# A change to a kernel

A Trainium2 kernel in Tile. Each change is traced through the code before it is run; then its result is given, and at the end why.

## The inputs

From the reference program:

~~~python
D_MODEL = 2048
BATCH = 1
SEQ = 256
DEPTH = 2
N_MIXERS = 2
N_HEADS = 8
HEAD_DIM_QK = 128
HEAD_DIM_V = 256
Q_BLOCK = 128
D_RNN = D_MODEL
N_RNN_BLOCKS = 8
RNN_BLOCK = D_RNN // N_RNN_BLOCKS
CONV_WIDTH = 4
RG_C = 8.0
D_FF = 4 * D_MODEL
D_PLE = 256
N_ATTN = (DEPTH + 1) // 2
N_REC = DEPTH // 2
EPS = 1e-6
kernel_name = 'hybrid_diffattn_rglru_sqrelu_ple'
_drawn_inputs = setup_inputs
def setup_inputs(seed: int = 0) -> dict:
    key = jax.random.key(seed)
    ks = jax.random.split(key, 32)
    f32 = jnp.float32
    D, H, DK, DV = D_MODEL, N_HEADS, HEAD_DIM_QK, HEAD_DIM_V
    def nrm(k, shape, scale):
        return jax.random.normal(k, shape, f32) * scale
    def gain(k, shape):
        return 1.0 + 0.05 * jax.random.normal(k, shape, f32)
    a_c = jax.random.uniform(ks[20], (N_REC, D_RNN), f32, 0.9, 0.999)
    s = a_c ** (1.0 / RG_C)
    lam_rec = jnp.log(s) - jnp.log1p(-s)
    return {
        'x': jax.random.normal(ks[0], (BATCH, SEQ, D), f32),
        'p': jax.random.normal(ks[1], (DEPTH, BATCH, SEQ, D_PLE), f32),
        'g_mix': gain(ks[2], (DEPTH, D)),
        'g_mlp': gain(ks[3], (DEPTH, D)),
        'g_ple': gain(ks[4], (DEPTH, D)),
        'w_qkv': nrm(ks[5], (N_ATTN, D, 4 * H * DK + H * DV), D ** -0.5),
        'g_q': gain(ks[6], (N_ATTN, DK)),
        'g_k': gain(ks[7], (N_ATTN, DK)),
        'lam_q1': nrm(ks[8], (N_ATTN, DK), 0.1),
        'lam_k1': nrm(ks[9], (N_ATTN, DK), 0.1),
        'lam_q2': nrm(ks[10], (N_ATTN, DK), 0.1),
        'lam_k2': nrm(ks[11], (N_ATTN, DK), 0.1),
        'g_sub': gain(ks[12], (N_ATTN, DV)),
        'w_o_attn': nrm(ks[13], (N_ATTN, H * DV, D), (H * DV) ** -0.5),
        'w_in_rec': nrm(ks[14], (N_REC, D, 2 * D_RNN), D ** -0.5),
        'conv_w': nrm(ks[15], (N_REC, CONV_WIDTH, D_RNN), CONV_WIDTH ** -0.5),
        'conv_b': nrm(ks[16], (N_REC, D_RNN), 0.01),
        'w_gate_a': nrm(ks[17], (N_REC, N_RNN_BLOCKS, RNN_BLOCK, RNN_BLOCK), RNN_BLOCK ** -0.5),
        'b_gate_a': nrm(ks[18], (N_REC, D_RNN), 0.01),
        'w_gate_x': nrm(ks[19], (N_REC, N_RNN_BLOCKS, RNN_BLOCK, RNN_BLOCK), RNN_BLOCK ** -0.5),
        'b_gate_x': nrm(ks[21], (N_REC, D_RNN), 0.01),
        'lam_rec': lam_rec,
        'w_o_rec': nrm(ks[22], (N_REC, D_RNN, D), D_RNN ** -0.5),
        'w_up': nrm(ks[23], (DEPTH, D, D_FF), D ** -0.5),
        'w_down': nrm(ks[24], (DEPTH, D_FF, D), D_FF ** -0.5),
        'w_ple_proj': nrm(ks[25], (DEPTH, D_PLE, D), D_PLE ** -0.5),
        'w_ple_gate': nrm(ks[26], (DEPTH, D, D), D ** -0.5),
    }
def setup_inputs(seed=0):
    import zlib
    import numpy as np
    out = dict(_drawn_inputs(seed))
    spreads = {}
    factors = {'g_ple': 7.817, 'conv_b': 4.552, 'b_gate_a': 64.0, 'b_gate_x': 30.094}
    for name, (base, spread) in spreads.items():
        noise = np.random.default_rng([zlib.crc32(name.encode()), seed]).standard_normal(out[name].shape)
        drawn = base * np.exp(spread * noise) if base else spread * noise
        out[name] = __import__('jax').numpy.asarray(drawn.astype(out[name].dtype))
    for name, factor in factors.items():
        out[name] = (out[name] * factor).astype(out[name].dtype)
    return out
~~~

## The kernel

This version passes the check below. Parts that the changes do not touch are left out, as marked.

~~~python
import math
from contextlib import ExitStack
import concourse.bass as bass
import concourse.tile as tile
from concourse import mybir
from concourse.masks import make_identity
from concourse._compat import with_exitstack
F32 = mybir.dt.float32
F32R = mybir.dt.float32r
AF = mybir.ActivationFunctionType
ALU = mybir.AluOpType
AX = mybir.AxisListType
ENG = mybir.EngineType
PSUM = bass.MemoryType.PSUM
P = 128
D = 2048
SEQ = 256
NT = SEQ // P
NH = 8
DK = 128
DV = 256
DFF = 4 * D
DPLE = 256
NB = 512
EPS = 1e-6
KT_D = D // P
KC = 4
SK = 2
W_RAW = 3
W_SPLIT = 4
GW_AT = 2
GELU_C = math.sqrt(2.0 / math.pi)
NEG = -3.0e38
# ... lines 34 to 40 stand in the diff
class Sub:
    own, blocks, form = None, None, None
    def __init__(self, chunk, k0):
        self.chunk, self.k0, self.hi, self.lo = chunk, k0, None, None
class Group:
    def __init__(self, w, k0, nk, n0, lhs, evict, flip=False):
        self.lhs, self.evict, self.nk, self.flip, self.subs, self.pre = lhs, evict, nk, flip, [], {}
        for c in range(0, nk, KC):
            n = min(KC, nk - c)
            r0 = (k0 + c) * P
            src = w[r0 : r0 + n * P, n0 : n0 + NB].rearrange("(c p) n -> p c n", p=P)
            ch = Chunk(src, n)
# ... lines 53 to 62 stand in the diff
        self.seven, self.hi, self.lo = seven, hi, lo
    def lhs(self, kt, t):
        return self.form(kt // 2, ((X11, X12), (X21, X22))[t][kt % 2])
    def form(self, j, f):
# ... lines 67 to 90 stand in the diff
                    s.blocks, s.form = bl, i
                    self.subs.append(s)
                    self.what.append((b, i, None))
            else:
                for n in range(2):
                    for j in range(BT // SK):
# ... lines 97 to 107 stand in the diff
    def products(self, i, s):
        b, form, nj = self.what[i]
        x, out = self.hid[b], []
        if nj is None:
            _, f, k = FORMS[form]
            for j in range(2):
                out.append((k,) + x.form(j, f) + (s.hi[:, j], s.lo[:, j]))
        else:
            n, j = nj
            for t in range(NT):
                for kk in range(SK):
                    out.append((self.plain(n)[t],) + x.lhs(2 * j + kk, t) + (s.hi[:, kk], s.lo[:, kk]))
        res = []
        for n, o in enumerate(out):
            k = o[0]
            same = [m for m, q in enumerate(out) if q[0] == k]
            res.append(o + (self.first[k] == i and n == same[0], self.last[k] == i and n == same[-1]))
        return res
@with_exitstack
def trunk_kernel(ctx: ExitStack, tc, a, out):
    nc = tc.nc
    cp = ctx.enter_context(tc.tile_pool(name="cp", bufs=1))
    wraw = ctx.enter_context(tc.tile_pool(name="wraw", bufs=W_RAW))
    wsp = ctx.enter_context(tc.tile_pool(name="wsp", bufs=W_SPLIT))
# ... lines 132 to 138 stand in the diff
        return wk.tile(shape, dtype, tag="t2", name="t2", bufs=3)
    def t1(shape, dtype=F32):
        return wk.tile(shape, dtype, tag="t1", name="t1", bufs=3)
    def big(shape, dtype=F32):
        return wk.tile(shape, dtype, tag="big", name="big", bufs=4)
    sm = ctx.enter_context(tc.tile_pool(name="sm", bufs=4))
    ps_acc = ctx.enter_context(tc.tile_pool(name="ps_acc", bufs=6, space=PSUM))
    ps_tp = ctx.enter_context(tc.tile_pool(name="ps_tp", bufs=2, space=PSUM))
    def psum(shape):
        return ps_acc.tile(shape, F32, tag="acc", name="acc")
    x = a["x"][0]
    p = a["p"]
    o_v = out[0].rearrange("(t p) d -> p t d", p=P)
    state = {"tick": 0}
    pending = []
    def defer(delay, fn):
        pending.append((state["tick"] + delay, len(pending), fn))
# ... lines 156 to 176 left out
    def load_rows(rows, names, queue=nc.gpsimd):
        at = 0
        for nm in names:
            v = vec_rows(a[nm]) if nm != "conv_w" else vec_rows(a[nm][0])
            queue.dma_start(rows[at : at + v.shape[0]], v)
            at += v.shape[0]
        return at
    def columns(rows, cols):
        n = cols.shape[1]
        tp = ps_tp.tile([P, NB], F32, name="tp")
        nc.tensor.transpose(tp[:, :n], rows[:n], ident[:n, :n])
        nc.vector.tensor_copy(cols, tp[:, :n])
    G_MIX, G_MLP, G_PLE = 0, 32, 64
# ... lines 190 to 194 left out
    warm = sm.tile([P, 8], F32, name="warm", bufs=1)
# ... lines 196 to 219 left out
        for i, nm in enumerate(("lam_q1", "lam_k1", "lam_q2", "lam_k2")):
# ... lines 221 to 240 left out
    def softplus_setup():
        def t(nm):
            return sm.tile([P, 16], F32, name=nm, bufs=1)
        neg, ab, u, s, s2, acc, ser = (t("sf" + c) for c in "nausqce")
# ... lines 245 to 251 left out
        nc.vector.tensor_scalar(acc, s2, 1.0 / 19, 1.0 / 17, op0=ALU.mult, op1=ALU.add)
        for d in (15, 13, 11, 9, 7, 5, 3, 1):
            nc.vector.tensor_tensor(acc, acc, s2, op=ALU.mult)
            nc.vector.tensor_scalar_add(acc, acc, 1.0 / d)
        nc.vector.scalar_tensor_tensor(ser, in0=acc, scalar=2.0, in1=s, op0=ALU.mult, op1=ALU.mult)
        nc.vector.scalar_tensor_tensor(ser, in0=neg, scalar=0.0, in1=ser, op0=ALU.max, op1=ALU.add)
        nc.vector.tensor_scalar_mul(sp8, ser, 8.0)
        nc.vector.tensor_scalar_mul(nsp8, ser, -8.0)
    def mm3(ps, lh, ll, rh, rl, start, stop):
        nc.tensor.matmul(ps, lhsT=lh, rhs=rh, start=start, stop=False)
        nc.tensor.matmul(ps, lhsT=lh, rhs=rl, start=False, stop=False)
        nc.tensor.matmul(ps, lhsT=ll, rhs=rh, start=False, stop=stop)
    def split(hi, lo, src):
        nc.scalar.copy(hi, src)
        nc.vector.tensor_tensor(lo, src, hi.bitcast(F32), op=ALU.subtract)
    def split_scaled(hi, lo, src, scale):
        nc.scalar.activation(hi, src, AF.Copy, scale=scale)
        nc.vector.scalar_tensor_tensor(lo, in0=src, scalar=scale, in1=hi.bitcast(F32), op0=ALU.mult, op1=ALU.subtract)
    def rstd(ss, n, width, name):
        m = sm.tile([P, n], F32, name=name + "_m")
        nc.gpsimd.tensor_scalar(m, ss, 1.0 / width, EPS, op0=ALU.mult, op1=ALU.add)
# ... lines 273 to 275 left out
    def x32(shape):
        return xp.tile(shape, F32R, tag="x32", name="x32")
    class Operand:
        def __init__(self, hi, lo):
            self.hi, self.lo = hi, lo
        def lhs(self, kt, t):
            return self.hi[:, kt, t * P : (t + 1) * P], self.lo[:, kt, t * P : (t + 1) * P]
    class Wide(Operand):
        def __init__(self):
            self.both = x32([P, KT_D, 2, SEQ])
            self.hi, self.lo = self.both[:, :, 0], self.both[:, :, 1]
    class Norm(Wide):
        def __init__(self, gcol):
            super().__init__()
            self.g = gcol
            self.ss = sm.tile([P, NT, D // NB], F32, name="n_ss", bufs=2)
            self.r = self.r2 = None
        def stat(self, nb):
# ... lines 294 to 298 left out
            if nb == D // NB - 1:
                tot = sm.tile([P, NT], F32, name="n_tot", bufs=2)
                nc.vector.tensor_reduce(tot, self.ss, axis=AX.X, op=ALU.add)
                self.r = rstd(tot, NT, D, "n")
                self.r2 = sm.tile([P, NT], F32, name="n_r2", bufs=2)
                nc.gpsimd.tensor_tensor(self.r2, self.r, self.r, op=ALU.mult)
        def transpose(self, nb, b):
            tp = ps_tp.tile([P, 2, SEQ], F32, name="tp")
            k0 = nb * 4 + b * 2
            for i in range(2):
                for t in range(NT):
                    nc.tensor.transpose(
                        tp[:, i, t * P : (t + 1) * P], h[:, t, (k0 + i) * P : (k0 + i + 1) * P], ident
                    )
            for i in range(2):
# ... lines 314 to 323 stand in the diff
        for s in subs:
            if not any(c is s.chunk for c in chunks[-2:]):
                chunks.append(s.chunk)
        cidx = {id(c): i for i, c in enumerate(chunks)}
        done = {"load": 0, "split": 0}
        turn = {"raw": 0, "split": 0}
        def load_to(i):
            while done["load"] < min(i + 1, len(chunks)):
                c = chunks[done["load"]]
                turn["raw"] += c.ring
                if c.ring and turn["raw"] % (W_RAW + 1) == 0:
                    c.raw = big([P, KC, NB])
                else:
                    c.raw = wraw.tile([P, KC, NB], F32, name="w_raw")
                if c.pre is not None:
                    c.pre()
                for dst, src in c.pieces:
                    if callable(src):
# ... lines 342 to 347 stand in the diff
            src = bl.of(FORMS[s.form][0])
# ... lines 349 to 358 stand in the diff
                s = subs[done["split"]]
                load_to(cidx[id(s.chunk)])
                if s.own is not None:
# ... lines 362 to 373 stand in the diff
                    if s.blocks is None:
                        split(s.hi, s.lo, s.chunk.raw[:, s.k0 : s.k0 + SK])
                    else:
                        split_form(s)
                done["split"] += 1
        j = 0
        for g in groups:
            seven = isinstance(g, SevenGroup)
            if seven:
                acc = {}
            else:
                acc = [psum([P, NB]) for _ in range(4 if g.flip else NT)]
            kt = 0
            for i, s in enumerate(g.subs):
                load_to(cidx[id(s.chunk)] + W_RAW - 1)
                if i in g.pre:
                    g.pre[i](split_to)
                split_to(j + W_SPLIT - 1)
                j += 1
                if s.own is not None:
                    continue
                if seven:
# ... lines 396 to 409 stand in the diff
                        fs = slice(f * P, (f + 1) * P)
                        for kk in range(SK):
                            k = kt + kk
                            parts = [
                                (acc[f][:, :SEQ], s.lo[:, kk, fs], x.hi[:, k]),
                                (acc[f], s.hi[:, kk, fs], x.both[:, k].rearrange("p a t -> p (a t)")),
                            ]
                            if k == 0:
                                parts.reverse()
                            for n, (o, lh, rh) in enumerate(parts):
                                nc.tensor.matmul(
                                    o, lhsT=lh, rhs=rh, start=k == 0 and n == 0, stop=k == g.nk - 1 and n == 1
                                )
                else:
                    for t in range(NT):
                        for kk in range(SK):
                            k = kt + kk
                            lh, ll = g.lhs(k, t)
                            mm3(acc[t], lh, ll, s.hi[:, kk], s.lo[:, kk], k == 0, k == g.nk - 1)
                kt += SK
                state["tick"] += 1
                run_due()
            g.evict(acc)
        run_due(everything=True)
    groups = []
    pT = {}
# ... lines 436 to 442 stand in the diff
                for t in range(NT):
                    nc.tensor.transpose(tp[:, k, t * P : (t + 1) * P], p_sb[:, t, k * P : (k + 1) * P], ident)
            split(pT[l].hi, pT[l].lo, tp)
        defer(4, transpose)
    n0 = Norm(G_MIX)
    attnT = [[big([P, 4, 3, P], F32R) for _ in range(2)] for _ in range(2)]
    qk = {}
    def qk_evict(which, hp):
        def evict(acc):
            qn = t4([P, NT, NB])
            for t in range(NT):
                nc.scalar.activation(qn[:, t], acc[t], AF.Copy, scale=n0.rt(t))
            ss = sm.tile([P, NT * 4], F32, name="q_ss")
            for t in range(NT):
                sq = t2([P, 4, DK])
                nc.scalar.activation(sq, acc[t], AF.Square, scale=n0.rt(t))
                nc.vector.tensor_reduce(ss[:, t * 4 : t * 4 + 4], sq, axis=AX.X, op=ALU.add)
            r = rstd(ss, NT * 4, DK, "q")
            def normalize():
                q8 = qn.rearrange("p t (g d) -> p (t g) d", d=DK)
                nc.vector.tensor_tensor(q8, q8, r.unsqueeze(2).broadcast_to([P, NT * 4, DK]), op=ALU.mult)
            defer(1, normalize)
            w = 0 if which == "q" else 2
            def transpose(b):
                if "t" not in qk:
                    qk["t"] = x32([P, 2, 4, 4, SEQ])
                hl = qk["t"][:, hp % 2, :, 2 * b : 2 * b + 2]
                tp = ps_tp.tile([P, 2, SEQ], F32, name="tp")
                for i in range(2):
                    g = 2 * b + i
                    for t in range(NT):
                        nc.tensor.transpose(tp[:, i, t * P : (t + 1) * P], qn[:, t, g * DK : (g + 1) * DK], ident)
                split_scaled(hl[:, w], hl[:, w + 1], tp, gqs if which == "q" else gks)
            for b in range(2):
                defer(3 + b, lambda b=b: transpose(b))
            if which == "k":
                defer(5, lambda: scores(hp))
        return evict
    def softmax(ps, heads, t, nk):
        n = len(heads)
        s = t2([P, n, 2, nk])
        for i, hd in enumerate(heads):
            nc.vector.scalar_tensor_tensor(
# ... lines 486 to 488 left out
                in1=ps[:, i],
                op0=ALU.mult,
                op1=ALU.add,
            )
        s2 = s.rearrange("p n c k -> p (n c) k")
        nm = sm.tile([P, 2 * n], F32, name="nm")
        nc.vector.tensor_reduce(nm, s2, axis=AX.X, op=ALU.max)
        nc.vector.tensor_scalar_mul(nm, nm, -1.0)
        z = sm.tile([P, n, 2], F32, name="z")
        zf = z.rearrange("p n c -> p (n c)")
        for i in range(2 * n):
            nc.scalar.activation(s2[:, i], s2[:, i], AF.Exp, bias=nm[:, i : i + 1], accum_out=zf[:, i : i + 1])
        nc.vector.reciprocal(zf, zf)
        nc.vector.tensor_scalar_mul(z[:, :, 1], z[:, :, 1], neg_lam)
        at = t1([P, n, nk])
# ... lines 504 to 509 left out
    def scores(hp):
# ... lines 511 to 517 left out
        def late(i):
            ps = psum([P, 1, 2, SEQ])
# ... lines 520 to 522 left out
        def early():
            ps = psum([P, 2, 2, P])
# ... lines 525 to 528 left out
        def transpose(i):
            tp = ps_tp.tile([P, 4, P], F32, name="tp")
            nc.tensor.transpose(tp[:, 0], at0[0][:, i], ident)
            nc.tensor.transpose(tp[:, 1], at1[i][:, 0, :P], ident)
            nc.tensor.transpose(tp[:, 2], at1[i][:, 0, P:], ident)
            hd = heads[i]
            split(attnT[hd // 4][0][:, hd % 4], attnT[hd // 4][1][:, hd % 4], tp[:, :3])
# ... lines 536 to 540 left out
    def v_evict(hp):
        def evict(acc):
# ... lines 543 to 547 left out
            def pv(t):
                ps = psum([P, 2, DV])
                for i in range(2):
                    hd = 2 * hp + i
                    blocks = [(0, 0)] if t == 0 else [(1, 0), (2, 1)]
                    for n, (b, kt) in enumerate(blocks):
                        vs = slice(i * DV, (i + 1) * DV)
                        ah, al = (at[:, hd % 4, b] for at in attnT[hd // 4])
                        mm3(ps[:, i], ah, al, vh[:, kt, vs], vl[:, kt, vs], n == 0, n == len(blocks) - 1)
                ss = sm.tile([P, 2], F32, name="o_ss")
                for i in range(2):
                    junk = t2([P, NB])
                    nc.scalar.activation(junk[:, :DV], ps[:, i], AF.Square, accum_out=ss[:, i : i + 1])
                r = rstd(ss, 2, DV, "o")
                def scale():
                    for i in range(2):
                        nc.vector.tensor_scalar_mul(on[:, t, i], ps[:, i], r[:, i : i + 1])
                defer(1, scale)
            def transpose(i):
                tp = ps_tp.tile([P, 2, SEQ], F32, name="tp")
                for hf in range(2):
                    for t in range(NT):
                        nc.tensor.transpose(
                            tp[:, hf, t * P : (t + 1) * P], on[:, t, i, hf * P : (hf + 1) * P], ident
                        )
                for hf in range(2):
                    kt = hp * 4 + 2 * i + hf
                    split_scaled(oT().hi[:, kt], oT().lo[:, kt], tp[:, hf], gss[:, hf : hf + 1])
            for t in range(NT):
                defer(1 + t, lambda t=t: pv(t))
            for i in range(2):
                defer(4 + i, lambda i=i: transpose(i))
        return evict
    def add_to_h(acc, nb, scale):
        for t in range(NT):
            hb = h[:, t, nb * NB : (nb + 1) * NB]
            if scale is None:
                nc.vector.tensor_tensor(hb, hb, acc[t], op=ALU.add)
            else:
                nc.vector.scalar_tensor_tensor(
                    hb, in0=acc[t], scalar=scale()[:, t : t + 1], in1=hb, op0=ALU.mult, op1=ALU.add
                )
    def residual_evict(nb, norm, scale=None):
        def evict(acc):
            add_to_h(acc, nb, scale)
            if norm is not None:
                norm().feed(nb)
        return evict
    def later(make):
        box = []
        def get():
            if not box:
                box.append(make())
            return box[0]
        return get
    w_qkv = a["w_qkv"][0]
    for hp in range(4):
        groups.append(Group(w_qkv, 0, KT_D, hp * NB, n0.lhs, qk_evict("q", hp)))
        groups.append(Group(w_qkv, 0, KT_D, D + hp * NB, n0.lhs, qk_evict("k", hp)))
    for hp in range(4):
        groups.append(Group(w_qkv, 0, KT_D, 2 * D + hp * NB, n0.lhs, v_evict(hp)))
    oT = later(Wide)
    n_mlp0 = later(lambda: Norm(G_MLP))
    for nb in range(4):
# ... lines 612 to 628 stand in the diff
                hid[b] = bt = batch(b)
                for j in range(2):
                    f = t4([P, 8, P]) if bt.seven else t2([P, 4, P])
                    x = f[:, X11:] if bt.seven else f
                    halves = (x[:, 0 : X21 - X11 + 1 : X21 - X11], x[:, X12 - X11 : X22 - X11 + 1])
                    for i in range(2):
                        ps = acc[2 * j + i]
                        other = t1([P, SEQ])
                        nc.scalar.copy(other, ps[:, SEQ:])
                        two = lambda v: v.rearrange("p (t c) -> p t c", t=2)
                        nc.vector.tensor_tensor(halves[i], two(ps[:, :SEQ]), two(other), op=ALU.add)
                    nc.scalar.activation(x, x, AF.Relu)
                    nc.scalar.activation(x, x, AF.Square)
                    if bt.seven:
                        nc.vector.tensor_tensor(
                            f[:, S3 : S1 + 1], f[:, X11 : X22 + 1 : X22 - X11],
                            f[:, X21 : X21 + 1].broadcast_to([P, 2, P]), op=ALU.subtract,
                        )
                        nc.vector.tensor_tensor(f[:, S2], f[:, S1], f[:, X11], op=ALU.add)
                        nc.vector.tensor_tensor(f[:, S4], f[:, X12], f[:, S2], op=ALU.subtract)
                    split(bt.hi[:, j], bt.lo[:, j], f[:, :X21] if bt.seven else f)
            return evict
        def up(b):
            g = Group(a["w_up"][l], 0, KT_D, b * NB, norm_in, up_evict(b), flip=True)
            for s in g.subs:
                s.chunk.ring = 1
            groups.append(g)
# ... lines 656 to 684 stand in the diff
            down(int(b % 4 == 0), range(max(b - 2, 0), b + 2))
        down(1, range(NBT - 2, NBT))
    def ple(l, norm_in, norm_out):
        pps, sgs = {}, {}
        def pp_evict(nb):
            def evict(acc):
                pps[nb] = v4([P, NT, NB])
                for t in range(NT):
                    nc.scalar.copy(pps[nb][:, t], acc[t])
            return evict
        def gate(acc, nb, t):
            nc.scalar.activation(sgs[nb][:, t], acc[t], AF.Sigmoid, scale=norm_in().rt(t))
        def gate_evict(nb):
            def evict(acc):
                sgs[nb] = t4([P, NT, NB])
                for t in range(NT):
# ... lines 701 to 708 stand in the diff
                hb = h[:, t, nb * NB : (nb + 1) * NB]
                sg = sgs[nb][:, t]
                nc.vector.tensor_tensor(sg, sg, pp[t] if isinstance(pp, list) else pp[:, t], op=ALU.mult)
                nc.vector.tensor_tensor(hb, hb, sg, op=ALU.add)
                if norm_out is None:
                    nc.sync.dma_start(o_v[:, t, nb * NB : (nb + 1) * NB], hb)
            if norm_out is not None:
                norm_out().feed(nb)
        for nb in range(4):
            g = Group(a["w_ple_gate"][l], 0, KT_D, nb * NB, lambda kt, t: norm_in().lhs(kt, t), gate_evict(nb))
            last = norm_out is None and nb == 3
            pp = Group(
                a["w_ple_proj"][l], 0, 2, nb * NB, lambda kt, t: pT[l].lhs(kt, t),
                (lambda acc: add(acc, 3)) if last else pp_evict(nb),
            )
            groups.extend([g, pp] if last else [pp, g])
# ... lines 725 to 731 left out
    def rg_tiles():
        if not rg:
            rg["h"] = [big([P, 8, SEQ]) for _ in range(2)]
            rg["r"], rg["th"] = big([P, 8, SEQ]), big([P, 8, SEQ])
        return rg
    def gate_weights():
        w = yT().both[:, 8:16]
        return w[:, :, 0], w[:, :, 1]
    def xr_evict(nb):
        half = nb // 2
        def evict(acc):
            rg_tiles()
            xr = t4([P, NT, NB])
            for t in range(NT):
                nc.scalar.activation(xr[:, t], acc[t], AF.Copy, scale=n_mix1().rt(t))
            xt = t4([P, 4, SEQ + 3])
            nc.gpsimd.memset(xt[:, :, 0:3], 0.0)
            xc = t4([P, 4, SEQ])
            xch = v4([P, 4, SEQ], F32R)
            xcl = v4([P, 4, SEQ], F32R)
            def conv(b):
                cs = slice(2 * b, 2 * b + 2)
                tp = ps_tp.tile([P, 2, SEQ], F32, name="tp")
                for i in range(2):
                    for t in range(NT):
                        c0 = (2 * b + i) * P
                        nc.tensor.transpose(tp[:, i, t * P : (t + 1) * P], xr[:, t, c0 : c0 + P], ident)
                nc.scalar.copy(xt[:, cs, 3:], tp)
                for i in range(2):
                    c = 2 * b + i
                    ct = nb * 4 + c
                    nc.scalar.activation(
                        xc[:, c], tp[:, i], AF.Identity, scale=conv_w[:, 48 + ct : 49 + ct], bias=conv_b[:, ct : ct + 1]
                    )
                    for j in range(3):
                        nc.vector.scalar_tensor_tensor(
                            xc[:, c], in0=xt[:, c, j : j + SEQ], scalar=conv_w[:, j * 16 + ct : j * 16 + ct + 1],
                            in1=xc[:, c], op0=ALU.mult, op1=ALU.add,
                        )
                split(xch[:, cs], xcl[:, cs], xc[:, cs])
            def gates(c):
# ... lines 773 to 776 left out
                ps = psum([P, 2, SEQ])
# ... lines 778 to 827 left out
    def gelu_evict(nb):
        def evict(acc):
# ... lines 830 to 840 left out
            def transpose(b):
                tp = ps_tp.tile([P, 2, SEQ], F32, name="tp")
                for i in range(2):
                    for t in range(NT):
                        c0 = (2 * b + i) * P
                        nc.tensor.transpose(tp[:, i, t * P : (t + 1) * P], y[:, t, c0 : c0 + P], ident)
                ks = slice(nb * 4 + 2 * b, nb * 4 + 2 * b + 2)
                hk = rg["h"][nb // 2][:, (nb % 2) * 4 + 2 * b : (nb % 2) * 4 + 2 * b + 2]
                hy = t2([P, 2, SEQ])
                nc.vector.scalar_tensor_tensor(hy, in0=tp, scalar=0.5, in1=hk, op0=ALU.mult, op1=ALU.mult)
                split(yT().hi[:, ks], yT().lo[:, ks], hy)
            for b in range(2):
                defer((4 if nb % 2 else 6) + b, lambda b=b: transpose(b))
        return evict
    def gate_chunk(nb):
        ch = Chunk(None, KC)
        v = lambda raw: raw.rearrange("p k n -> p (k n)").rearrange("p (n g k j) -> p n g k j", n=2, g=2, k=2)
        ch.pieces = [
            (
                lambda raw, n=n, g=g: v(raw)[:, n, g],
                a[nm][0, 2 * nb + n].rearrange("(k q) j -> q k j", q=P),
            )
            for g, nm in enumerate(("w_gate_a", "w_gate_x"))
            for n in range(2)
        ]
        subs = [Sub(ch, k) for k in range(0, KC, SK)]
        def own(s):
            es = slice(2 * s.k0, 2 * s.k0 + 4)
            gh, gl = gate_weights()
            split(gh[:, es], gl[:, es], s.chunk.raw[:, s.k0 : s.k0 + SK].rearrange("p k (e j) -> p (k e) j", e=2))
        for s in subs:
            s.own = own
        return subs
# ... lines 874 to 876 left out
    for nb, at in enumerate((1, 2, 4, 6)):
        g = rec[at]
        s0, s1 = gate_chunk(nb)
        g.subs = g.subs[:GW_AT] + [s0] + g.subs[GW_AT : GW_AT + 2] + [s1] + g.subs[GW_AT + 2 :]
    groups.extend(rec)
    n_mlp1 = later(lambda: Norm(G_MLP + 16))
    for nb in range(4):
        groups.append(Group(a["w_o_rec"][0], 0, KT_D, nb * NB, lambda kt, t: yT().lhs(kt, t), residual_evict(nb, n_mlp1)))
# ... lines 885 to 887 left out
    first = groups[0]
    chunks = [first.subs[i].chunk for i in range(0, len(first.subs), KC // SK)]
    w0 = w_qkv[: KC * P, :NB].rearrange("(c p) n -> p c n", p=P)
    chunks[0].pieces = []
    for k in range(0, KC, SK):
        chunks[0].pieces += [
            (None, lambda k=k: load_x(k * P, SK * P)),
            (lambda raw, k=k: raw[:, k : k + SK], w0[:, k : k + SK]),
        ]
    for i in range(1, 4):
        chunks[i].pre = lambda i=i: load_x(i * NB, NB)
    def feed_x(i):
        n0.transpose(i // 2, i % 2)
        if i % 2 == 1:
            n0.stat(i // 2)
    first.pre = {i: (lambda _, i=i: feed_x(i + 1)) for i in range(7)}
    def begin(split_to):
        with tc.manual_schedule(engines={ENG.DVE, ENG.Activation, ENG.PE}):
            nc.scalar.activation(warm, mhalf, AF.Copy)
            columns(rows_g, cols_g)
            for i in range(2):
                feed_x(i)
                split_to(i)
    first.pre[0] = begin
    defer(1, const_loads)
    defer(3, mask_setup)
# ... lines 914 to 920 stand in the diff
    "w_o_attn", "w_in_rec", "conv_w", "conv_b", "w_gate_a", "b_gate_a", "w_gate_x", "b_gate_x", "lam_rec", "w_o_rec",
    "w_up", "w_down", "w_ple_proj", "w_ple_gate",
]
_OUTS = [((1, SEQ, D), "float32")]
def kernel(**inputs):
    import numpy as _np
    import concourse.bacc as _bacc
    import concourse.tile as _tile
    from concourse import mybir as _mybir
    from concourse.bass_utils import run_bass_kernel_spmd as _run
    nc = _bacc.Bacc("TRN2", target_bir_lowering=False, num_devices=1)
    arrays, args = {}, {}
    for name in _INS:
        v = _np.ascontiguousarray(inputs[name])
        arrays[f"in_{name}_dram"] = v
        args[name] = nc.dram_tensor(f"in_{name}_dram", v.shape, _mybir.dt.from_np(v.dtype), kind="ExternalInput").ap()
    shape, dtype = _OUTS[0]
    out = nc.dram_tensor("out_0_dram", shape, _mybir.dt.from_np(_np.dtype(dtype)), kind="ExternalOutput").ap()
# ... lines 939 to 942 left out
~~~

## The check

Each version is built for the chip and then run in the instruction-level simulator with its race detector on. The run must end, and the outputs must be finite and agree with the reference within bounds. A version can fail by a data race, a semaphore race, a deadlock, NaN or inf, wrong values, a read of memory that it has not written, or a refusal by the build. The simulator fills memory that was never written with NaN and refuses most reads of bytes that still belong to an earlier tile. Tile gives a tile its slot at its first write; tiles of one tag take their slots in the order in which the code first writes them, while other ready work may be reordered; a deadlock over slots is found when the kernel is built.

## Change 1, to the kernel above

~~~diff
--- before.py
+++ after.py
@@ -34,7 +34,7 @@
 def lambda_init(i):
     return 0.8 - 0.6 * math.exp(-0.3 * i)
 class Chunk:
-    ring = 0
+    ring, more = 0, None
     def __init__(self, src, nk):
         self.nk, self.raw, self.pre = nk, None, None
         self.pieces = [(lambda raw: raw[:, :nk], src)]
@@ -53,10 +53,10 @@
             self.subs += [Sub(ch, s) for s in range(0, n, SK)]
 S3, S1, S2, S4, X11, X12, X22, X21 = range(8)
 FORMS = (
-    ("W11", X11, "P1"), ("U1", S1, "P5"), ("T2", S2, "P6"), ("T3", S3, "P7"), ("W21", X12, "P2"),
-    ("T4", X22, "P4"), ("W22", S4, "P3"),
+    ("W11", X11, "P1"), ("W21", X12, "P2"), ("W22", S4, "P3"), ("U1", S1, "P5"), ("T2", S2, "P6"),
+    ("T3", S3, "P7"), ("T4", X22, "P4"),
 )
-SUMS = {"U1": ("W11", "W12"), "T2": ("U1", "W22"), "T4": ("T2", "W21"), "T3": ("W12", "W22")}
+SUMS = {"T2": ("U1", "W22", ALU.add), "T3": ("T2", "W11", ALU.subtract), "T4": ("T2", "W21", ALU.add)}
 BT = 4
 class Batch:
     def __init__(self, seven, hi, lo):
@@ -67,24 +67,31 @@
         f -= 0 if self.seven else X11
         return self.hi[:, j, f], self.lo[:, j, f]
 class Blocks:
-    def __init__(self, w, b, n0):
+    def __init__(self, w, b, n0, seven):
         r0 = b * BT * P
         rows = w[r0 : r0 + BT * P].rearrange("(c p) n -> p c n", p=P)
-        self.chunks = [Chunk(rows[:, :, n0 + i * NB : n0 + (i + 1) * NB], BT) for i in range(2)]
-        for c in self.chunks:
+        cols = [rows[:, :, n0 + i * NB : n0 + (i + 1) * NB] for i in range(2)]
+        self.chunks = [Chunk(c, BT) for c in cols]
+        for i, c in enumerate(self.chunks):
             c.ring = 1
+            if seven:
+                half = lambda raw, i: raw[:, i * SK : (i + 1) * SK]
+                c.pieces = [(lambda raw, i=i: half(raw, i), cols[c is self.chunks[1]][:, i::2]) for i in range(2)]
+        if seven:
+            self.chunks[1].more = (lambda raw: raw[:, :SK], cols[0][:, 0::2])
         self.sums = {}
     def of(self, name):
         if name in self.sums:
             return self.sums[name]
-        return self.chunks[int(name[2]) - 1].raw[:, int(name[1]) - 1 :: 2]
+        n, k = {"W11": (0, 0), "W21": (0, 1), "U1": (1, 0), "W22": (1, 1)}[name]
+        return self.chunks[n].raw[:, k * SK : (k + 1) * SK]
 class SevenGroup:
     flip = False
-    def __init__(self, w, batches, n0, hid, middle, evict):
-        self.hid, self.middle, self.evict, self.subs, self.pre = hid, middle, evict, [], {}
+    def __init__(self, w, batches, n0, hid, done, evict):
+        self.hid, self.done, self.evict, self.subs, self.pre = hid, done, evict, [], {}
         self.what = []
         for b, seven in batches:
-            bl = Blocks(w, b, n0)
+            bl = Blocks(w, b, n0, seven)
             if seven:
                 for i, (form, _, _) in enumerate(FORMS):
                     s = Sub(bl.chunks[0 if form in ("W11", "W21") else 1], 0)
@@ -97,11 +104,11 @@
                         self.subs.append(Sub(bl.chunks[n], j * SK))
                         self.what.append((b, None, (n, j)))
         self.first, self.last = {}, {}
+        self.aside = ("P4", "P7") if len(self.subs) % len(FORMS) else ("P4",)
         for i, (_, form, nj) in enumerate(self.what):
             for k in [FORMS[form][2]] if nj is None else self.plain(nj[0]):
                 self.first.setdefault(k, i)
                 self.last[k] = i
-        self.mid = max(self.last[k] for k in ("P1", "P5", "P6", "P7"))
     @staticmethod
     def plain(n):
         return (("P2", "P4"), ("P3", "Z"))[n]
@@ -132,7 +139,7 @@
     xp = ctx.enter_context(tc.tile_pool(name="xp", bufs=2))
     wk = ctx.enter_context(tc.tile_pool(name="wk", bufs=2))
     def t4(shape, dtype=F32):
-        return wk.tile(shape, dtype, tag="t4", name="t4", bufs=3)
+        return wk.tile(shape, dtype, tag="t4", name="t4", bufs=4)
     def v4(shape, dtype=F32):
         return wk.tile(shape, dtype, tag="v4", name="v4", bufs=2)
     def t2(shape, dtype=F32):
@@ -314,10 +321,10 @@
                 split_scaled(self.hi[:, k0 + i], self.lo[:, k0 + i], tp[:, i], gain(self.g + k0 + i))
         def rt(self, t):
             return self.r[:, t : t + 1]
-        def feed(self, nb):
+        def feed(self, nb, after=1):
             self.stat(nb)
             for b in range(2):
-                defer(1 + b, lambda b=b: self.transpose(nb, b))
+                defer(after + b, lambda b=b: self.transpose(nb, b))
     def stream(groups):
         subs = [s for g in groups for s in g.subs]
         chunks = []
@@ -342,6 +349,8 @@
                         src()
                     else:
                         nc.sync.dma_start(dst(c.raw), src)
+                if c.more is not None:
+                    nc.gpsimd.dma_start(c.more[0](c.raw), c.more[1], accum_op=ALU.add)
                 done["load"] += 1
         def split_form(s):
             bl = s.blocks
@@ -349,10 +358,9 @@
             nc.scalar.copy(s.hi, src)
             after = FORMS[s.form + 1][0] if s.form + 1 < len(FORMS) else None
             if after in SUMS:
-                load_to(cidx[id(bl.chunks[1])])
-                one, two = (bl.of(nm) for nm in SUMS[after])
+                one, two, op = SUMS[after]
                 bl.sums[after] = t4([P, SK, NB])
-                nc.vector.tensor_tensor(bl.sums[after], one, two, op=ALU.add)
+                nc.vector.tensor_tensor(bl.sums[after], bl.of(one), bl.of(two), op=op)
             nc.vector.tensor_tensor(s.lo, src, s.hi.bitcast(F32), op=ALU.subtract)
         def split_to(i):
             while done["split"] < min(i + 1, len(subs)):
@@ -362,12 +370,8 @@
                     s.own(s)
                 else:
                     turn["split"] += s.chunk.ring
-                    at = turn["split"] % (W_SPLIT + 2) if s.chunk.ring else 2
-                    if at == 0:
+                    if s.chunk.ring and turn["split"] % (W_SPLIT + 1) == 0:
                         s.hi, s.lo = (v4([P, SK, NB], F32R) for _ in range(2))
-                    elif at == 1:
-                        both = big([P, 2, SK, NB], F32R)
-                        s.hi, s.lo = both[:, 0], both[:, 1]
                     else:
                         s.hi = wsp.tile([P, SK, NB], F32R, name="w_hi")
                         s.lo = wsp.tile([P, SK, NB], F32R, name="w_lo")
@@ -396,14 +400,15 @@
                     prods = g.products(i, s)
                     for q in prods:
                         if q[0] not in acc:
-                            acc[q[0]] = ps_tp.tile([P, NB], F32, name="tp") if q[0] in ("P3", "Z") else psum([P, NB])
+                            acc[q[0]] = ps_tp.tile([P, NB], F32, name="tp") if q[0] in g.aside else psum([P, NB])
                     for k, lh, ll, rh, rl, first, last in prods:
                         nc.tensor.matmul(acc[k], lhsT=lh, rhs=rh, start=first, stop=False)
                         nc.tensor.matmul(acc[k], lhsT=ll, rhs=rh, start=False, stop=False)
                     for k, lh, ll, rh, rl, first, last in prods:
                         nc.tensor.matmul(acc[k], lhsT=lh, rhs=rl, start=False, stop=last)
-                    if i == g.mid:
-                        g.middle(acc)
+                    for k in acc:
+                        if g.last[k] == i:
+                            g.done(k, acc)
                 elif g.flip:
                     x = g.lhs()
                     for f in range(4):
@@ -436,7 +441,8 @@
     def p_setup(l):
         p_sb = t2([P, NT, DPLE])
         nc.gpsimd.dma_start(p_sb, p[l, 0].rearrange("(t q) d -> q t d", q=P))
-        pT[l] = Operand(*(wk.tile([P, 2, SEQ], F32R, name="pT" + c, bufs=1) for c in "hl"))
+        both = big([P, 2, 2, SEQ], F32R)
+        pT[l] = Operand(both[:, 0], both[:, 1])
         def transpose():
             tp = ps_tp.tile([P, 2, SEQ], F32, name="tp")
             for k in range(2):
@@ -612,17 +618,21 @@
         groups.append(Group(a["w_o_attn"][0], 0, KT_D, nb * NB, lambda kt, t: oT().lhs(kt, t), residual_evict(nb, n_mlp0)))
     NBT = DFF // (BT * P)
     SLOTS = 4
+    ALONE = {"P2": (0, 0), "P4": (1, 0), "P3": (0, 1), "Z": (1, 1)}
     def is_seven(b):
-        return b % 2 == 0
+        return b % SLOTS != 1
     def mlp(l, norm_in, norm_out):
         hid, space = {}, {}
         def batch(b):
+            at = b % SLOTS
             if not is_seven(b):
                 both = big([P, 2, 2, 4, P], F32R)
                 return Batch(False, both[:, 0], both[:, 1])
+            if at == 3:
+                return Batch(True, big([P, 2, 7, P], F32R), big([P, 2, 7, P], F32R))
             if "x" not in space:
                 space["x"] = x32([P, 2, 2, 2, 7, P])
-            both = space["x"][:, b % SLOTS // 2]
+            both = space["x"][:, at // 2]
             return Batch(True, both[:, 0], both[:, 1])
         def up_evict(b):
             def evict(acc):
@@ -656,29 +666,43 @@
         def down(half, bs):
             n0 = half * 2 * NB
             hs = [slice(n0 + i * NB, n0 + (i + 1) * NB) for i in range(2)]
-            keep = {}
-            def middle(acc):
-                c1, cb = t4([P, 2, NB]), t4([P, 2, NB])
-                keep["P1"], keep["M"], keep["B"], keep["N"] = c1[:, 0], c1[:, 1], cb[:, 0], cb[:, 1]
-                nc.scalar.copy(keep["P1"], acc["P1"])
-                nc.vector.tensor_tensor(keep["M"], keep["P1"], acc["P6"], op=ALU.subtract)
-                nc.vector.tensor_tensor(keep["B"], acc["P7"], keep["M"], op=ALU.add)
-                for k, o in (("M", "M"), ("N", "B")):
-                    nc.vector.scalar_tensor_tensor(
-                        keep[k], in0=acc["P5"], scalar=-1.0, in1=keep[o], op0=ALU.mult, op1=ALU.subtract
-                    )
+            keep, have = {}, set()
+            def add(t, n, part):
+                hb = h[:, t, hs[n]]
+                nc.vector.scalar_tensor_tensor(
+                    hb, in0=part, scalar=norm_in().r2[:, t : t + 1], in1=hb, op0=ALU.mult, op1=ALU.add
+                )
+            def done(k, acc):
+                have.add(k)
+                if k in ALONE:
+                    add(*ALONE[k], acc[k])
+                if k == "P1":
+                    c1 = t4([P, 2, NB])
+                    keep["P1"], keep["M"] = c1[:, 0], c1[:, 1]
+                    nc.scalar.copy(keep["P1"], acc["P1"])
+                if "A" not in have and {"P1", "P6"} <= have:
+                    have.add("A")
+                    nc.vector.tensor_tensor(keep["M"], keep["P1"], acc["P6"], op=ALU.subtract)
+                if "B" not in have and {"A", "P7"} <= have:
+                    have.add("B")
+                    cb = t4([P, 2, NB])
+                    keep["B"], keep["N"] = cb[:, 0], cb[:, 1]
+                    nc.vector.tensor_tensor(keep["B"], acc["P7"], keep["M"], op=ALU.add)
+                if "M" not in have and {"B", "P5"} <= have:
+                    have.add("M")
+                    for q, o in (("M", "M"), ("N", "B")):
+                        nc.vector.scalar_tensor_tensor(
+                            keep[q], in0=acc["P5"], scalar=-1.0, in1=keep[o], op0=ALU.mult, op1=ALU.subtract
+                        )
             def evict(acc):
-                r2 = norm_in().r2
-                for t, n, ps, other in ((0, 0, "P2", "P1"), (1, 0, "P4", "B"), (0, 1, "P3", "M"), (1, 1, "Z", "N")):
-                    hb = h[:, t, hs[n]]
-                    for part in (acc[ps], keep[other]):
-                        nc.vector.scalar_tensor_tensor(
-                            hb, in0=part, scalar=r2[:, t : t + 1], in1=hb, op0=ALU.mult, op1=ALU.add
-                        )
+                for q, at in (("P1", (0, 0)), ("B", (1, 0)), ("M", (0, 1)), ("N", (1, 1))):
+                    add(*at, keep[q])
                 if bs[-1] == NBT - 1:
                     for n in range(2):
-                        norm_out().feed(2 * half + n)
-            groups.append(SevenGroup(a["w_down"][l], [(b, is_seven(b)) for b in bs], n0, hid, middle, evict))
+                        norm_out().feed(2 * half + n, 2 + 2 * n)
+                    if half == 0:
+                        p_setup(l)
+            groups.append(SevenGroup(a["w_down"][l], [(b, is_seven(b)) for b in bs], n0, hid, done, evict))
         for b in range(0, NBT, 2):
             up(b)
             up(b + 1)
@@ -701,8 +725,6 @@
                     gate(acc, nb, t)
                 if nb in pps:
                     add(pps[nb], nb)
-                if nb == 3 and l == 0:
-                    defer(8, lambda: p_setup(1))
             return evict
         def add(pp, nb):
             for t in range(NT):
@@ -914,7 +936,6 @@
     defer(5, const_columns)
     defer(9, lam_setup)
     defer(12, softplus_setup)
-    defer(40, lambda: p_setup(0))
     stream(groups)
 _INS = [
     "x", "p", "g_mix", "g_mlp", "g_ple", "w_qkv", "g_q", "g_k", "lam_q1", "lam_k1", "lam_q2", "lam_k2", "g_sub",
~~~

### Trace

**1. Hunks in order.**
- `Chunk` gains `more`.
- `FORMS` is reordered; `SUMS` becomes three entries carrying an op.
- `Blocks` loads halves packed. Chunk 1 gets an accumulating DMA, and `of` has a new index map.
- `SevenGroup` takes `done`, adds `aside` and drops `mid`.
- Tag `t4` goes from 3 to 4 bufs.
- `feed` takes `after`.
- `load_to` issues `c.more` on gpsimd; `split_form` drops its `load_to`.
- `split_to` loses the `big` branch, so its period is 5.
- The PSUM choice uses `aside`; `done` is called per finished accumulator.
- `pT` moves from its own tag to `big`.
- `is_seven` covers three batches of four; batch 3 of four takes two `big` tiles.
- `middle` becomes `done`; `evict` shrinks; `p_setup` moves into the MLP's half 0 evict.

**2. Does the packed load give the right blocks?** `cols[c is self.chunks[1]][:, i::2]` is evaluated at once, so chunk 0 holds k-tiles 0,2 in `raw[:, 0:2]` and 1,3 in `raw[:, 2:4]`. These are the old W11 and W21. Chunk 1 holds W12 and W22, and `more` adds `cols[0][:, 0::2]`, which is W11, into `raw[:, :SK]`. That gives W11+W12, the old U1. `of` maps W11 (0,0), W21 (0,1), U1 (1,0), W22 (1,1), all consistent. `lambda raw, i=i` binds each i.

**3. Is the accumulating DMA legal and ordered?** It is issued by `nc.gpsimd`, and the Trainium skill's DMA page ties accumulation to SWDGE. Both sides are fp32. The page warns that an accumulate beside another access of the same bytes loses data unless the earlier DMA's semaphore is waited on. The sync DMA to `raw[:, :SK]` and the accumulate touch one tile, so Tile records a write-after-write dependency and emits that wait. The later read `bl.of("U1")` depends on the accumulate in the same way.

**4. Are sums made before use?** Split of form 3 (U1) makes T2 = U1+W22. Split of form 4 (T2) makes T3 = T2−W11 = W12+W22, the old T3. Split of form 5 (T3) makes T4 = T2+W21, the old T4. U1 sits on chunk 1, and `load_to(cidx[id(s.chunk)])` precedes it, so the dropped `load_to` is not missed. The product pairs U1/S1/P5, W22/S4/P3 and so on are unchanged.

**5. Does chunk 0's raw tile live long enough?** It is read until the split of form 5. Ring chunks run three `wraw` then one `big`, so chunk i+4 may need i's slot. That load is issued at the first compute of chunk i+2, after all seven splits. At the ring's end: up has 16×4 = 64 chunks and down 2×32 = 64, so chunk 128 is the `big` one. Batch 15 owns 127 and 128. The ple chunks then take the slots of 125, 126, 127. Gate chunk 1, which is i+4 for i = 127, takes 127's. No load precedes a late read.

**6. Split buffers.** The period is four `wsp` pairs plus one `v4` pair. `split_to(j + W_SPLIT - 1)` keeps four subs alive, so sub j+5 never meets a live pair. Non-ring subs use four `wsp` pairs, which also suffices.

**7. Can `t4` jam with four slots?** In the last seven batch, computing W11 comes after the split of U1, so T2 is taken, then `c1`. Computing W21 comes after T3 is made, and W22 after T4. Live: T2, c1, T3, T4, exactly four. `cb` comes at P7 (form 5); every reader of T2 and T3 is already in the code. Group (12..15) is followed by (14,15): at its last sub the splits reach form 2 of the next group, which makes no sum. Then `evict` frees `c1` and `cb`. No cycle.

**8. PSUM.** Groups containing a plain batch have 11 or 25 subs, not a multiple of 7. Eight keys result: P4 and P7 in `ps_tp` (2), six in `ps_acc` (6). Group (14,15) has 14 subs and no Z: P4 aside, six in `ps_acc`. Would a deferred transpose need `tp` while both are held? In plain groups none is pending, since the up evicts defer nothing. In (14,15) the deferred transposes run at ticks 2 to 5 after the half 0 evict. P4 starts at sub index 6 and leaves one slot anyway.

**9. `done` values.** Where the last batch is a seven batch, the order on it is P1, P2, P3, P5, P6 (A), P7 (B, then M, as P5 is in `have`), P4. A = P1−P6, B = P7+A, M = −P5−A, N = −P5−B: the same expressions as `middle`. `ALONE` plus `evict` adds P2+P1, P4+B, P3+M, Z+N at the old places. Without a plain batch Z is absent, correctly contributing zero. Each VectorE instruction has at most one PSUM tensor input.

**10. Hidden batches.** Batches 0 and 2 of each four share `space["x"]`. Batch 4 overwrites slot 0 after down(0, 0..3), the last reader of batch 0. Batch 6 overwrites slot 1 after down(1, 2..5). In `big`, the worst points are: up(3) with batch 1, batch 3 twice and the ring raw; up(5) with batch 3 twice, 5, raw; up(7) with 5, 7 twice, raw. Four each time, and each predecessor is last read by an earlier group.

**11. `pT` in `big`.** At its first write, tick 4 of group (14,15), the live tiles are batch 15's two, chunk 128 and pT: four. Batch 13 ended in the previous group. Its last reader, the pp group, comes before rec's `rg_tiles` takes all four. Both layers call `p_setup(l)`, and the pp group starts 14 ticks later, so `pT[l]` exists and is written.

**12. Late norm transposes.** After the final evict at tick T, `feed(2, 2)` and `feed(3, 4)` are due at T+2 to T+5. pp takes T+1; gate sub 0 ends at T+2, sub 3 at T+5. k-tiles 8,9 are needed at sub 4 and 14,15 at sub 7, after they are written. `stat` runs inside `feed`, so `r` is ready.

**13. Space.** `t4` adds one slot sized by `[P, 4, SEQ + 3]`, 4144 bytes; the pT tags release 2×2048 = 4096. Growth is about 48 to 64 bytes. The visible large tags together with `h` come to about 206,000 bytes of about 212,800, and the `cp` and `sm` contents are partly left out, so the total cannot be formed. This remains a small risk.

**14. Weighing.** No fault was followed to a failure. The riskiest new access is the accumulate into `raw[:, :SK]`, closed by Tile's dependency on the `nc.sync.dma_start(dst(c.raw), src)` that writes the same tile first. Next are the exactly full `t4` and `big` counts, which close by code order. The forecast is a pass, with space and slot order as residual doubts.

Verdict before the run: it passes the check (chance of passing: 79 in 100).

### Result

The version passed the check.

## Why change 1 passed

A near version deadlocked:

~~~text
DeadlockException: Deadlock detected!
Tile big_106 (needed by I-1729, InstTensorTensor from kernel.py::272) is waiting for a slot of tag 'big' (without tag= or offset=, a tile's tag is its name) of pool 'wk' (bufs=4); all of that tag's slots are held by big_103, big_104, big_105, big_1265.
Tile tp_1771 (needed by I-1772, InstMatmult from kernel.py::479) is waiting for a slot of tag 'tp' (without tag= or offset=, a tile's tag is its name) of pool 'ps_tp' (bufs=2); all of that tag's slots are held by tp_1724, tp_1747.
[cut]
~~~

From that version to this one:

~~~diff
--- before.py
+++ after.py
@@ -105,4 +105,5 @@
                         self.what.append((b, None, (n, j)))
         self.first, self.last = {}, {}
+        self.aside = ("P4", "P7") if len(self.subs) % len(FORMS) else ("P4",)
         for i, (_, form, nj) in enumerate(self.what):
             for k in [FORMS[form][2]] if nj is None else self.plain(nj[0]):
@@ -321,8 +322,8 @@
         def rt(self, t):
             return self.r[:, t : t + 1]
-        def feed(self, nb):
+        def feed(self, nb, after=1):
             self.stat(nb)
             for b in range(2):
-                defer(1 + b, lambda b=b: self.transpose(nb, b))
+                defer(after + b, lambda b=b: self.transpose(nb, b))
     def stream(groups):
         subs = [s for g in groups for s in g.subs]
@@ -400,5 +401,5 @@
                     for q in prods:
                         if q[0] not in acc:
-                            acc[q[0]] = ps_tp.tile([P, NB], F32, name="tp") if q[0] in ("P7", "P4") else psum([P, NB])
+                            acc[q[0]] = ps_tp.tile([P, NB], F32, name="tp") if q[0] in g.aside else psum([P, NB])
                     for k, lh, ll, rh, rl, first, last in prods:
                         nc.tensor.matmul(acc[k], lhsT=lh, rhs=rh, start=first, stop=False)
@@ -699,5 +700,7 @@
                 if bs[-1] == NBT - 1:
                     for n in range(2):
-                        norm_out().feed(2 * half + n)
+                        norm_out().feed(2 * half + n, 2 + 2 * n)
+                    if half == 0:
+                        p_setup(l)
             groups.append(SevenGroup(a["w_down"][l], [(b, is_seven(b)) for b in bs], n0, hid, done, evict))
         for b in range(0, NBT, 2):
@@ -723,6 +726,4 @@
                 if nb in pps:
                     add(pps[nb], nb)
-                if nb == 3 and l == 0:
-                    defer(8, lambda: p_setup(1))
             return evict
         def add(pp, nb):
@@ -936,5 +937,4 @@
     defer(9, lam_setup)
     defer(12, softplus_setup)
-    defer(40, lambda: p_setup(0))
     stream(groups)
 _INS = [
~~~

The version holds because `pT` now enters `big` only after the attention tiles are dead.

`attnT` makes four `big` tiles, and `big` has `bufs=4`. In the near version `p_setup(0)` ran at `defer(40, lambda: p_setup(0))`, and its split came four ticks later, at 44. `scores(2)` is deferred to tick 53: six q/k groups of eight subs give 48, plus 5. The second pair of `attnT` is first written after that. `pT` therefore held a slot that `attnT[1][1]` needed, and it is not read until the `w_ple_proj` groups after the MLP.

The message fits. `big_103` to `big_106` are consecutive, so likely the four `attnT` tiles. `big_1265` is likely `pT`'s `both`. `InstTensorTensor` is likely the write of `lo` in `split`. The wait for `tp_1771` likely closes the cycle: transposes whose results cannot be split keep both `tp` slots, so PE never reaches the products that would release `attnT[0]`.

The passing version calls `p_setup(l)` under `if half == 0:` in the last such `evict`. When `pT` is written, `big` holds batch 15's two tiles, one ring chunk and `pT`: four.

Before change 1 the early call was safe because `pT` had its own tags with `bufs=1`. The rule comes from the message: a tile waits while all of its tag's slots are held.

The trace in hindsight. Step 11 decided it: "batch 15's two, chunk 128 and pT: four", recounted and right. It places the last reader before `rg_tiles` takes all four slots, but does not name the earlier danger that the near version met, the four `attnT` tiles in the attention phase.

The recounts agree: 64 + 64 ring chunks, 11, 25 or 14 subs, four live `t4` tiles, and about 206,000 bytes for the visible large tags together with `h`.

Step 13 rested partly on left-out tiles of `cp` and `sm`; the pass settles that space suffices. It also settles the exactly full `big` and `t4` counts, and in the simulator the order of the accumulating DMA. Chip behaviour was not run.

To carry over. When a long-lived tile is moved into a shared tag, count that tag's live tiles at the new tile's first write and at every later first write up to its last reader, including tiles created early but written late.
